# A change to a kernel

A Trainium2 kernel in raw Bass. Each change is traced through the code before it is run; then its result is given, and at the end why.

## The inputs

From the reference program:

~~~python
D_MODEL = 1024
BATCH = 1
SEQ = 512
DEPTH = 2
MEM_LEN = 256
GRID_W = 64
CHUNK = 128
Q_BLOCK = 128
EPS = 1e-6
GM_GROUPS = 4
GM_GROUP_DIM = 128
GM_WIDTH = GM_GROUPS * GM_GROUP_DIM
HEAD_DIM = 64
N_Q_HEADS = 8
N_KV_HEADS = 2
Q_PER_KV = N_Q_HEADS // N_KV_HEADS
ATT_WIDTH = N_Q_HEADS * HEAD_DIM
KV_WIDTH = N_KV_HEADS * HEAD_DIM
ROPE_THETA = 10000.0
MIX_WIDTH = GM_WIDTH + ATT_WIDTH
IN_WIDTH = 2 * GM_WIDTH + ATT_WIDTH + 2 * KV_WIDTH
SPLITS = (GM_WIDTH, 2 * GM_WIDTH, 2 * GM_WIDTH + ATT_WIDTH, 2 * GM_WIDTH + ATT_WIDTH + KV_WIDTH)
X_HEADS = 4
X_HEAD_DIM = D_MODEL // X_HEADS
N_EXPERTS = 16
EC_FACTOR = 2
EXPERT_FF = 1024
PLE_DIM = 256
N_EVEN = (DEPTH + 1) // 2
N_ODD = DEPTH // 2
RWKV_HEADS = 8
RWKV_HEAD_DIM = 64
RWKV_WIDTH = RWKV_HEADS * RWKV_HEAD_DIM
DECAY_RANK = 64
ICLR_RANK = 64
GATE_RANK = 128
RWKV_SHIFT_COLS = 3 * RWKV_WIDTH + DECAY_RANK + ICLR_RANK
RWKV_COLS = RWKV_SHIFT_COLS + GATE_RANK
RWKV_GN_EPS = 64e-5
HYENA_COLS = 3 * HYENA_WIDTH
def setup_inputs(seed=0):
    out = dict(first_inputs(seed))
    for name, value in second_inputs(seed + 1).items():
        if name != "x":
            out[name + "_2"] = value
    return out
def setup_inputs(seed=0):
    import zlib
    import numpy as np
    out = dict(_drawn_inputs(seed))
    spreads = {}
    factors = {'xattn_norm_g': 4.101,
     'mem_norm_g': 3.825,
     'rwkv_w_up_2': 2.758,
     'rwkv_a0_2': 6.008,
     'rwkv_ln_w_2': 8.0,
     'rwkv_ln_b_2': 8.0,
     'hy_f_freq_2': 2.73,
     'na_norm_2': 8.0,
     'na_q_g_2': 8.0,
     'na_k_g_2': 8.0,
     'na_rpb_2': 8.0,
     'ffn_norm_2': 4.071,
     'ffn_conv_b_2': 4.104,
     'ple_norm_2': 150.154}
    for name, (base, spread) in spreads.items():
        noise = np.random.default_rng([zlib.crc32(name.encode()), seed]).standard_normal(out[name].shape)
        drawn = base * np.exp(spread * noise) if base else spread * noise
        out[name] = jnp.asarray(drawn.astype(out[name].dtype))
    for name, factor in factors.items():
        out[name] = (out[name] * factor).astype(out[name].dtype)
    return out
~~~

## The kernel

This version passes the check below. Parts that the changes do not touch are left out, as marked.

~~~python
import math
from contextlib import ExitStack, contextmanager
import numpy as np
# ... lines 4 to 9 stand in the diff
AX_X = mybir.AxisListType.X
P = 128
T = 512
D = 1024
KT = D // P
TT = T // P
BANK = 512
EPS = 1e-6
GRID_W = 64
MEM = 256
HEAD = 64
HALF = 64
# ... lines 22 to 24 left out
FF = 2816
FT = FF // P
# ... lines 27 to 30 left out
RING = 4
SLOT_COLS = 512
class Ring:
    def __init__(self, nc, ctx, pieces):
        self.tile = ctx.enter_context(nc.sbuf_tensor("weight_ring", [P, RING, KT, SLOT_COLS], F32))
        self.landed = [ctx.enter_context(nc.semaphore(f"weights_landed{i}")) for i in range(RING)]
        self.used = ctx.enter_context(nc.semaphore("weights_used"))
        self.pieces = pieces
        self.issued = 0
        self.fed = 0
        self.taken = 0
    def feed(self, sp, n):
        self.fed += n
        while self.issued < min(len(self.pieces), self.fed + RING):
            i = self.issued
            if i >= RING:
                sp.wait_ge(self.used, i - RING + 1)
            src = self.pieces[i]
            rows, cols = src.shape
# ... lines 50 to 67 stand in the diff
        out = [ctx.enter_context(nc.semaphore(s)) for s in sems]
        with nc.Block(no_gpsimd_drain=True) as block:
            yield block, out
        for s in out:
            nc.sync.sem_clear(s)
def linker(eng, sem):
    count = [0]
    def link(ins):
        count[0] += 1
        ins.then_inc(sem, 1)
        eng.wait_ge(sem, count[0])
        return ins
    return link
def col_pieces(w, rows, cols, step=SLOT_COLS):
    out = []
    for c in range(0, cols, step):
# ... lines 84 to 150 stand in the diff
    last = [max(i for i, (g, _) in enumerate(tiles) if g == gg) for gg in range(len(groups))]
    with ExitStack() as ctx:
        sq = K.sbuf(ctx, "squares", [P, 4, n_tok])
        root = K.sbuf(ctx, "roots", [P, 2, n_tok])
        block, (sq_ready, summed, root_ready, rinv_ready, scaled) = ctx.enter_context(stage(
            nc, "squares_ready", "squares_summed", "roots_ready", "inverse_roots_ready", "scaled"))
        @block.gpsimd
        def _(pool):
            for i, (g, t) in enumerate(tiles):
                if i >= 4:
                    pool.wait_ge(summed, i - 3)
                pool.tensor_tensor(sq[:, i % 4, :], src[:, t, 0:n_tok], src[:, t, 0:n_tok], ALU.mult)\
                    .then_inc(sq_ready, 1)
# ... lines 164 to 172 left out
        def _(act):
            for g in range(len(groups)):
                act.wait_ge(summed, last[g] + 1)
                if g >= 2:
                    act.wait_ge(scaled, last[g - 2] + 1)
                act.activation(root[:, g % 2, :], K.psum[:, g % 2, 0:n_tok], ACT.Sqrt,
                               bias=K.eps[:, 0:1] if eps is None else eps, scale=inv_n).then_inc(root_ready, 1)
# ... lines 180 to 189 left out
def norm(K, src, dst, gain):
    rms(K, src, lambda t: dst[:, t, :], [list(range(KT))], K.ones, 1.0 / D, lambda t: gain[:, t:t + 1])
def attention(K, heads, n_keys, q_of, k_of, v_of, out_of, scale, window=False):
    nc = K.nc
    n_k, n_s, n_d, base = heads["k_pieces"], n_keys // P, heads["d_pieces"], heads["out_base"]
    width = heads["d_width"]
    nh = heads["n"]
    n = nh * TT
    with ExitStack() as ctx:
# ... lines 199 to 212 left out
        def _(sp):
            K.ring.feed(sp, 0)
            if window:
# ... lines 216 to 218 left out
                for h in range(nh):
                    if h >= 2:
                        sp.wait_ge(exp_done, TT * (h - 1))
                    for odd in range(2):
                        src = bass.AP(tensor=pad.tensor, offset=pad.offset + (h * n_dr + 1 - odd) * wide,
                                      ap=[[1, GRID_W], [wide, 14], [1, GRID_W]])
                        sp.dma_start(table[HALF * odd:HALF * odd + HALF, h % 2], src).then_inc((landed0, landed1)[h % 2], 16)
# ... lines 226 to 258 left out
        def keep(dve, h):
            for d in range(n_d):
                dve.wait_ge(out_ready, n_d * h + d + 1)
                p0 = base(h)
                src = K.psum[p0:p0 + width, 4 + (h % 2) * n_d + d, :]
                if window:
                    src = src.rearrange("p (r c) -> p r c", c=GRID_W)[:, :, ::-1]
                dve.tensor_copy(out_of(h, d), src).then_inc(out_kept, 1)
        @block.vector
        def _(dve):
            link = linker(dve, dlink)
            for i in range(n):
                b = i % 2
                dve.wait_ge(scores, i + 1)
                src = ps_s(i)
                if window:
# ... lines 275 to 279 left out
                    src = scored[:, b, :]
                link(dve.reduce_max(st[:, b, 0:1], src, AX_X))
                dve.tensor_scalar(st[:, b, 1:2], st[:, b, 0:1], -scale, None, ALU.mult).then_inc(nmax_ready, 1)
# ... lines 283 to 290 left out
        def _(act):
            def copy(i):
# ... lines 293 to 298 left out
            for i in range(n):
# ... lines 300 to 302 left out
                src = scored[:, i % 2, :] if window else ps_s(i)
# ... lines 304 to 308 left out
        if window:
            @block.gpsimd
            def _(pool):
                pool.wait_ge(mask_landed, 16)
                for h in range(nh):
                    pool.wait_ge((landed0, landed1)[h % 2], 32 * (h // 2 + 1))
                    pool.tensor_scalar(table[:, h % 2], table[:, h % 2], 1.0 / scale, None, ALU.mult).then_inc(bias_scaled, 1)
                    pool.wait_ge(bias_scaled, h + 1)
                    pool.tensor_tensor(table[:, h % 2], table[:, h % 2],
                                       mask[:, :].unsqueeze(1).to_broadcast([P, 14, GRID_W]), ALU.add)\
# ... lines 319 to 324 stand in the diff
    linear(K, src, D, [feature(), feature()], add_to_residual(K), lambda i: "dve")
def rope(K, qk, tiles):
    nc = K.nc
    with ExitStack() as ctx:
        tab = K.sbuf(ctx, "rope_tables", [P, 2, T])
        part = K.sbuf(ctx, "rope_parts", [P, 2, T])
        block, (landed, swapped, link_s) = ctx.enter_context(stage(nc, "rope_landed", "swapped", "dve_link"))
        @block.sync
        def _(sp):
            sp.dma_start(tab[:, :, :], K.dram["rope"].rearrange("(a p) t -> p a t", p=P)).then_inc(landed, 16)
            K.ring.feed(sp, 0)
        @block.tensor
        def _(pe):
            for i, t in enumerate(tiles):
                pe.matmul(K.psum[:, i, :], K.swap, qk[:, t, :], start=True, stop=True).then_inc(swapped, 1)
# ... lines 340 to 348 left out
def spatial_gate(K, l, u, v, cols):
    nc = K.nc
    with ExitStack() as ctx:
# ... lines 352 to 356 left out
        block, (landed, normed, alink, mixed, dlink, root) = ctx.enter_context(stage(
            nc, "gate_landed", "v_normed", "act_link", "mixed_ready", "dve_link", "roots_ready"))
        @block.sync
        def _(sp):
            sp.dma_start(ws[:, :, :], K.dram["gm_w_s"][l].rearrange("j (g i) -> j g i", g=4)).then_inc(landed, 16)
            src = K.dram["gm_b_s"][l:l + 1, :].to_broadcast([P, 512])
            sp.dma_start(bs[:, :, :], src.rearrange("p (g i) -> p g i", g=4)).then_inc(landed, 16)
            K.ring.feed(sp, 0)
        @block.scalar
        def _(act):
            link = linker(act, alink)
            for t in range(TT):
                link(act.activation(sq[:, :], v[:, t, :], ACT.Square, accum_out=st[:, 0, t:t + 1]))
            act.activation(st[:, 1, :], st[:, 0, :], ACT.Sqrt, bias=K.eps[:, 0:1], scale=1.0 / 512)\
                .then_inc(root, 1)
# ... lines 372 to 381 left out
        def _(dve):
# ... lines 383 to 388 left out
            for g in range(4):
                dve.wait_ge(mixed, g + 1)
                link(dve.tensor_scalar(mix[:, :], K.psum[:, g, :], cols[:, g:g + 1], None, ALU.mult))
                link(dve.tensor_tensor(mix[:, :].rearrange("p (n i) -> p n i", n=TT),
                                       mix[:, :].rearrange("p (n i) -> p n i", n=TT),
                                       bs[:, g:g + 1, :].to_broadcast([P, TT, P]), ALU.add))
                link(dve.tensor_tensor(u[:, g, :], u[:, g, :], mix[:, :], ALU.mult))
def mixer(K, l):
# ... lines 397 to 405 stand in the diff
            norm(K, K.x, h, c("mix_norm_g", KT))
            with ExitStack() as short:
                v = K.sbuf(short, "v", [P, TT, 512])
# ... lines 409 to 436 stand in the diff
    with ExitStack() as ctx:
        q = K.sbuf(ctx, "q", [P, KT, T])
        k = K.sbuf(ctx, "k", [P, KT, MEM])
        v = K.sbuf(ctx, "v", [P, MEM // P, D])
        o = K.sbuf(ctx, "o", [P, KT, T])
        norm(K, K.x, o, K.cols("xattn_norm_g", l, KT))
        linear(K, o, D, [feature(), feature()],
               lambda i, eng, ps, link: eng.copy(q[:, i, :], ps) if i % 2 else eng.tensor_copy(q[:, i, :], ps),
               lambda i: "act" if i % 2 else "dve")
        def evac(i, eng, ps, link):
# ... lines 447 to 456 stand in the diff
                  v_of=lambda h_, d, s: v[:, s, (2 * h_ + d) * P:(2 * h_ + d + 1) * P],
                  out_of=lambda h_, d: o[:, 2 * h_ + d, :], scale=(D // 4) ** -0.5)
        project_back(K, o)
def choose(K, l, h, gather, scatter, affT_out=None):
# ... lines 461 to 474 left out
        block, (landed, logits, nmax, exps, affs, turned, kept, dlink, picked, spread, tables) = ctx.enter_context(stage(
            nc, "router_landed", "logits_ready", "neg_max_ready", "exp_done", "affinities_ready", "affinities_turned",
            "affinities_kept", "dve_link", "chosen_ready", "chosen_spread", "tables_made"))
        @block.sync
        def _(sp):
            sp.dma_start(wr[:, :, :], K.dram["w_router"][l].rearrange("p (k e) -> p k e", e=NE)).then_inc(landed, 16)
            sp.dma_start(sel[:, :], K.dram["row_selectors"]).then_inc(landed, 16)
            K.ring.feed(sp, 0)
        @block.gpsimd
        def _(pool):
            pool.iota(tok_id[:, :], [[P, TT]], base=0, channel_multiplier=1,
                      allow_small_or_imprecise_dtypes=True).then_inc(tables, 1)
            pool.iota(tok_row[:, :], [[1, T]], base=0, channel_multiplier=0,
                      allow_small_or_imprecise_dtypes=True).then_inc(tables, 1)
# ... lines 489 to 511 left out
        def _(act):
            act.wait_ge(nmax, 1)
            for t in range(TT):
                act.activation(aff[:, t, :], K.psum[:, 0, t * NE:(t + 1) * NE], ACT.Exp, bias=st[:, 1, t:t + 1],
                               accum_out=st[:, 2, t:t + 1]).then_inc(exps, 1)
# ... lines 517 to 545 left out
def pick_tokens(K, h, gather, xs):
    nc = K.nc
    with ExitStack() as ctx:
        ht = K.sbuf(ctx, "h_by_token", [P, TT, D])
        block, (turned, kept, picked, copied, acopied) = ctx.enter_context(stage(
            nc, "h_turned", "h_kept", "tokens_picked", "copied_dve", "copied_act"))
        @block.sync
        def _(sp):
            K.ring.feed(sp, 0)
        @block.tensor
        def _(pe):
# ... lines 557 to 563 left out
            for i in range(2 * KT):
                half, k = divmod(i, KT)
# ... lines 566 to 582 left out
        def _(dve):
            for i in range(0, 2 * KT, 2):
                dve.wait_ge(picked, i + 1)
                dve.tensor_copy(xs[:, i % KT, (i // KT) * 512:(i // KT + 1) * 512], K.psum[:, 2 + i % 6, :])\
                    .then_inc(copied, 1)
def run_experts(K, xs, ys):
    nc, ring = K.nc, K.ring
    NE = N_EXPERTS
    with ExitStack() as ctx:
# ... lines 592 to 594 left out
        first = ring.fed
        block, (gate_kept, hid_ready, turned, hidT_kept, y_kept) = ctx.enter_context(stage(
            nc, "gate_kept", "hidden_ready", "hidden_turned", "hidden_t_kept", "y_kept"))
        piece = lambda e, j: first + 6 * e + j + 1
        @block.sync
        def _(sp):
            ring.feed(sp, 6 * NE)
# ... lines 602 to 665 left out
        def _(sp):
            K.ring.feed(sp, 0)
        @block.tensor
        def _(pe):
            for d in range(KT):
                for p in range(N_EXPERTS // 2):
                    ins = pe.matmul(K.psum[:, d, :], ys[:, p, d * P:(d + 1) * P], scatter[:, p, :],
                                    start=p == 0, stop=p == N_EXPERTS // 2 - 1)
                ins.then_inc(ready, 1)
        @block.vector
        def _(dve):
            for d in range(KT):
                dve.wait_ge(ready, d + 1)
                dve.tensor_tensor(K.x[:, d, :], K.psum[:, d, :], K.x[:, d, :], ALU.add).then_inc(added, 1)
# ... lines 680 to 710 left out
        def _(sp):
            K.ring.feed(sp, 0)
# ... lines 713 to 723 left out
        def _(act):
            act.activation(sg[:, :], z[:, 13, :], ACT.Sigmoid).then_inc(alink, 1)
            for d in range(2):
                act.wait_ge(mixed, d + 1)
                act.activation(wa[0:HALF, d, :], wa[0:HALF, d, :], ACT.Tanh).then_inc(alink, 1)
def rwkv_operands(K, hp, d, z, wa, lora, w, free, eC, bonus):
    nc = K.nc
    col = lambda name, l=0, n=4: K.cols(name, l, n)[:, hp:hp + 1]
    mu = K.cols("rwkv_mu_2", d, 13)
    with ExitStack() as ctx:
        block, (dlink, proj, gates, ssum, root, csum, exps, bon, made) = ctx.enter_context(stage(
            nc, "dve_link", "low_rank_ready", "gates_ready", "square_sums", "roots_ready", "decay_sums_ready",
            "exps_ready", "bonus_ready", "products_made"))
# ... lines 737 to 739 left out
        def _(sp):
            K.ring.feed(sp, 0)
# ... lines 742 to 822 left out
        def _(sp):
            K.ring.feed(sp, 0)
# ... lines 825 to 844 left out
        def _(act):
            for i in range(3):
                for d in range(2):
                    act.wait_ge(ready, 2 * i + d + 1)
                    act.activation(w[d][:, ops[i][0], :], K.psum[:, 2 * i + d, :], ACT.Copy,
                                   scale=-1.0 if i == 2 else 1.0).then_inc(akept, 1)
# ... lines 851 to 879 left out
        def _(sp):
            K.ring.feed(sp, 0)
# ... lines 882 to 928 left out
def rwkv_states(K, w, eC, y):
    nc = K.nc
    with ExitStack() as ctx:
        w1 = K.sbuf(ctx, "state_reads", [P, 2, HALF])
        state = K.sbuf(ctx, "states", [P, 2, 2, HALF])
        block, (zeroed, w1_ready, w1_kept, sa_ready, sa_kept, s_ready, s_kept, y_ready, y_link) = ctx.enter_context(stage(
            nc, "states_zeroed", "w1_ready", "w1_kept", "sa_ready", "sa_kept", "s_ready", "s_kept", "y_ready", "y_link"))
        order = [list(range(NCH)), list(range(NCH - 1, -1, -1))]
        @block.sync
        def _(sp):
            K.ring.feed(sp, 0)
        @block.gpsimd
        def _(pool):
            pool.memset(state[:, :, :, :], 0.0).then_inc(zeroed, 1)
# ... lines 943 to 948 left out
        def _(pe):
            rows = lambda h: slice(HALF * h, HALF * h + HALF)
            at = lambda d, step: slice(order[d][step] * HALF, (order[d][step] + 1) * HALF)
# ... lines 952 to 1017 left out
        def _(sp):
            K.ring.feed(sp, 0)
# ... lines 1020 to 1060 left out
        K.resets = K.sbuf(ctx, "chunk_resets", [P, T])
# ... lines 1062 to 1072 left out
            def _(pool):
                pool.memset(K.resets[:, :], 1.0).then_inc(made, 1)
                pool.wait_ge(made, 1)
                pool.memset(chunks(K.resets[:, :])[:, :, 0:1], 0.0).then_inc(made, 1)
                pool.wait_ge(made, 2)
# ... lines 1078 to 1090 left out
def conv3(dve, link, out, ps, w, b, last=True):
    link(dve.tensor_scalar(out, ps, w[1], b, ALU.mult, ALU.add))
    link(dve.scalar_tensor_tensor(out=out[:, 1:T], in0=ps[:, 0:T - 1], scalar=w[0], in1=out[:, 1:T],
                                  op0=ALU.mult, op1=ALU.add))
# ... lines 1095 to 1103 left out
        block, (landed, product, reduced, sines, dlink) = ctx.enter_context(stage(
            nc, "filter_landed", "product_ready", "argument_reduced", "sine_ready", "dve_link"))
# ... lines 1106 to 1138 left out
        def _(act):
            for i in range(3):
                act.wait_ge(reduced, i + 1)
                act.activation(hid[:, :], arg[:, :], ACT.Sin).then_inc(sines, 1)
# ... lines 1143 to 1148 left out
        block, (landed, product, decayed, squared, summed, total, root, dlink) = ctx.enter_context(stage(
            nc, "landed", "taps_ready", "taps_decayed", "taps_squared", "squares_summed", "total_ready", "root_ready",
            "dve_link"))
        @block.sync
        def _(sp):
            sp.dma_start(w4[:, :, :], K.dram["hy_f_w4_2"].rearrange("f (a c) -> f a c", a=2)).then_inc(landed, 16)
            sp.dma_start(decay[:, :, :], K.dram["decay"].rearrange("(t p) c -> p t c", p=P)).then_inc(landed, 16)
            K.ring.feed(sp, 0)
# ... lines 1157 to 1192 left out
def tokens_first(K, src, dst):
    with stage(K.nc, "turned", "kept") as (block, (turned, kept)):
        @block.sync
        def _(sp):
            K.ring.feed(sp, 0)
        @block.tensor
        def _(pe):
            for t in range(TT):
                for c in range(4):
                    ins = pe.transpose(K.psum[:, t, c * P:(c + 1) * P], src[:, c, t * P:(t + 1) * P], K.ident)
                ins.then_inc(turned, 1)
        @block.scalar
        def _(act):
            for t in range(TT):
                act.wait_ge(turned, t + 1)
                act.copy(dst[:, t, :], K.psum[:, t, :]).then_inc(kept, 1)
def spectra(K, tab, taps, st, scale, ks, ss):
    with stage(K.nc, "spectrum_ready", "kept_dve", "kept_act", "tables_landed") as (block, (ready, kept, akept, landed)):
        @block.sync
        def _(sp):
            for a in range(2):
                sp.dma_start(tab[:, a], K.dram["dft"][a].rearrange("(t p) f -> p t f", p=P)).then_inc(landed, 16)
            K.ring.feed(sp, 0)
        @block.tensor
        def _(pe):
            pe.wait_ge(landed, 32)
            for f in range(TT):
                for a in range(2):
                    for b, src in enumerate((taps, st)):
# ... lines 1222 to 1228 left out
                        ins.then_inc(ready, 1)
        @block.vector
        def _(dve):
            for j in range(2 * TT):
                dve.wait_ge(ready, 2 * j + 1)
                dve.tensor_tensor(ks[:, j % 2, j // 2, :], K.psum[:, 2 * j % 8, :], scale[:, :], ALU.mult).then_inc(kept, 1)
        @block.scalar
        def _(act):
            for j in range(2 * TT):
                act.wait_ge(ready, 2 * j + 2)
                act.copy(ss[:, j % 2, j // 2, :], K.psum[:, (2 * j + 1) % 8, :]).then_inc(akept, 1)
def filtered(K, tab, ks, ss, tmp, sv, x0, out):
    with stage(K.nc, "dve_link", "landed", "product_made", "signal_ready") as (block, (dlink, landed, made, ready)):
        @block.sync
        def _(sp):
            for a in range(2):
                sp.dma_start(tab[:, a], K.dram["idft"][a].rearrange("(f p) t -> p f t", p=P)).then_inc(landed, 16)
            K.ring.feed(sp, 0)
        @block.vector
        def _(dve):
            link = linker(dve, dlink)
            for f in range(TT):
# ... lines 1251 to 1256 left out
                dve.tensor_tensor(si, tmp[:, 0, :], tmp[:, 1, :], ALU.subtract).then_inc(made, 1)
                dve.wait_ge(made, f + 1)
            for c in range(4):
                dve.wait_ge(ready, c + 1)
# ... lines 1261 to 1264 left out
        def _(pe):
            pe.wait_ge(landed, 32)
            for f in range(TT):
                pe.wait_ge(made, f + 1)
                for c in range(4):
# ... lines 1270 to 1272 left out
                    if f == TT - 1:
                        ins.then_inc(ready, 1)
def hyena(K, u):
    nc = K.nc
    x0, x1, v = u[:, 0:4, :], u[:, 4:8, :], u[:, 8:12, :]
    with ExitStack() as ctx:
        taps = K.sbuf(ctx, "taps", [P, 8, 512])
        scale = K.sbuf(ctx, "filter_scale", [P, 512])
# ... lines 1281 to 1286 left out
            def _(dve):
                dve.tensor_tensor(v, v, x1, ALU.mult).then_inc(gated, 1)
# ... lines 1289 to 1291 left out
        ks = K.sbuf(ctx, "filter_spectrum", [P, 2, TT, 512])
        ss = K.sbuf(ctx, "signal_spectrum", [P, 2, TT, 512])
        spectra(K, tab, taps, st, scale, ks, ss)
        filtered(K, tab, ks, ss, taps, v, x0, lambda c: x1[:, c, :])
def conv_ffn(K, l):
    nc, ring = K.nc, K.ring
    with ExitStack() as ctx:
        hidden = K.sbuf(ctx, "ffn_hidden", [P, FT, T])
# ... lines 1300 to 1362 stand in the diff
    with ExitStack() as ctx:
        p = K.sbuf(ctx, "p", [P, 2, T])
        g = K.sbuf(ctx, "gate", [P, KT, T])
        h = K.sbuf(ctx, "h", [P, KT, T])
        with stage(nc, "landed") as (block, (landed,)):
            @block.sync
            def _(sp):
                sp.dma_start(p[:, :, :], K.dram["p_2"][l].rearrange("(k p) t -> p k t", p=P)).then_inc(landed, 16)
                K.ring.feed(sp, 0)
                sp.wait_ge(landed, 16)
# ... lines 1373 to 1375 left out
        def evac(i, dve, ps, link):
            link(dve.tensor_tensor(g[:, i, :], ps, g[:, i, :], ALU.mult))
            return dve.tensor_tensor(K.x[:, i, :], K.x[:, i, :], g[:, i, :], ALU.add)
        linear(K, p, 256, [feature(), feature()], evac, lambda i: "dve")
# ... lines 1380 to 1391 stand in the diff
                    grid = lambda a: a.rearrange("p (r c) -> p r c", c=GRID_W)
# ... lines 1393 to 1412 stand in the diff
        ya = K.sbuf(ctx, "rwkv_out", [P, 4, T])
        with ExitStack() as inner:
            z = K.sbuf(inner, "z_rwkv", [P, 14, T])
            with ExitStack() as short:
# ... lines 1417 to 1440 left out
def column_layout():
    at, out = 0, {}
# ... lines 1443 to 1455 left out
def build(nc, dram, out):
    K = Core()
    K.nc, K.dram = nc, dram
    layout, n_cols = column_layout()
    with ExitStack() as ctx:
        K.psum = ctx.enter_context(nc.psum_tensor("psum", [P, 8, BANK], F32))
        K.x = ctx.enter_context(nc.sbuf_tensor("x", [P, KT, T], F32))
        const = ctx.enter_context(nc.sbuf_tensor("constants", [P, N_CONST * P], F32))
        cols = ctx.enter_context(nc.sbuf_tensor("columns", [P, n_cols], F32))
        eps = ctx.enter_context(nc.sbuf_tensor("eps", [P, 4], F32))
        K.ident, K.ones, K.ones_head, K.swap = (const[:, i * P:(i + 1) * P] for i in range(4))
        K.const = const
        K.eps = eps
        def column(name, l, n):
            at, per = layout[name]
            return cols[:, at + l * per:at + l * per + n]
        K.cols = column
        stored = ctx.enter_context(nc.semaphore("result_stored"))
        K.ring = Ring(nc, ctx, weight_pieces(dram))
        with stage(nc, "landed", "made") as (block, (landed, made)):
# ... lines 1476 to 1483 left out
            def _(pool):
                for i, v in enumerate((EPS, GN_EPS, 0.0, 1e-12)):
                    pool.memset(eps[:, i:i + 1], v).then_inc(made, 1)
                pool.wait_ge(made, 4)
        with nc.sbuf_tensor("memory", [P, KT, MEM], F32) as mem:
            K.mem = mem
            with stage(nc, "landed") as (block, (landed,)):
                @block.sync
                def _(sp):
                    sp.dma_start(mem[:, :, :], dram["mem"].rearrange("(k p) t -> p k t", p=P)).then_inc(landed, 16)
                    sp.wait_ge(landed, 16)
# ... lines 1495 to 1504 left out
            def _(sp):
                sp.dma_start(out.rearrange("(k p) t -> p k t", p=P), K.x[:, :, :]).then_inc(stored, 16)
                sp.wait_ge(stored, 16)
def weight_pieces(dram):
# ... lines 1509 to 1518 left out
    out += col_pieces(dram["mix_w_in_2"][0][:, 0:1792], D, 1792)
    out += col_pieces(dram["mix_w_in_2"][0][:, 1792:3328], D, 1536)
    out += col_pieces(dram["mix_w_out_2"][0], D, D)
    for l in range(2):
        if l == 1:
# ... lines 1524 to 1530 stand in the diff
N_CONST = 10
def constants():
    c = np.zeros((P, N_CONST, P), np.float32)
    i = np.arange(P)
# ... lines 1535 to 1545 left out
def rope_tables():
    rows = T // GRID_W
    row = np.repeat(np.arange(rows, dtype=np.float32), GRID_W)
    col = np.tile(np.arange(GRID_W, dtype=np.float32), rows)
# ... lines 1550 to 1555 left out
def hyena_tables():
# ... lines 1557 to 1561 left out
    lo, hi = math.log(1e-2) / 1.5, math.log(1e-2) / 0.3
# ... lines 1563 to 1570 left out
def layouts(a):
# ... lines 1572 to 1583 left out
    cols = np.zeros((P, n_cols), np.float32)
    def put(name, l, v):
        at, n = layout[name]
# ... lines 1587 to 1642 left out
def kernel(**inputs):
# ... lines 1644 to 1646 left out
    arrays, dram = {}, {}
    for name, a in layouts({k: np.asarray(v) for k, v in inputs.items()}).items():
        a = np.ascontiguousarray(a)
        arrays[f"in_{name}"] = a
        dram[name] = nc.dram_tensor(f"in_{name}", a.shape, mybir.dt.from_np(a.dtype), kind="ExternalInput").ap()
# ... lines 1652 to 1655 left out
~~~

## The check

Each version is built for the chip and then run in the instruction-level simulator with its race detector on. The run must end, and the outputs must be finite and agree with the reference within bounds. A version can fail by a data race, a semaphore race, a deadlock, NaN or inf, wrong values, a read of memory that it has not written, or a refusal by the build. The simulator fills memory that was never written with NaN and refuses most reads of bytes that still belong to an earlier tile.

## Change 1, to the kernel above

~~~diff
--- before.py
+++ after.py
@@ -4,6 +4,7 @@
 import concourse.bass as bass
 from concourse import mybir
 F32 = mybir.dt.float32
+F32R = mybir.dt.float32r
 U32 = mybir.dt.uint32
 ALU = mybir.AluOpType
 ACT = mybir.ActivationFunctionType
@@ -50,18 +51,18 @@
             dst = self.tile[:, i % RING, 0:rows // P, 0:cols]
             sp.dma_start(dst, src.rearrange("(k p) n -> p k n", p=P)).then_inc(self.landed[i % RING], 16)
             self.issued += 1
-    def take(self, pe):
+    def take(self, eng):
         i = self.taken
         self.taken += 1
-        pe.wait_ge(self.landed[i % RING], 16 * (i // RING + 1))
+        eng.wait_ge(self.landed[i % RING], 16 * (i // RING + 1))
         return self.tile[:, i % RING]
     def done(self, ins):
         ins.then_inc(self.used, 1)
 class Core:
     made = 0
-    def sbuf(self, ctx, name, shape):
+    def sbuf(self, ctx, name, shape, dtype=F32):
         self.made += 1
-        return ctx.enter_context(self.nc.sbuf_tensor(f"{name}_{self.made}", shape, F32))
+        return ctx.enter_context(self.nc.sbuf_tensor(f"{name}_{self.made}", shape, dtype))
 @contextmanager
 def stage(nc, *sems):
     with ExitStack() as ctx:
@@ -84,67 +85,143 @@
         for r in range(0, rows, KT * P):
             out.append(w[r:min(r + KT * P, rows), c:min(c + step, cols)])
     return out
-def linear(K, src, rows, outs_of, evac, engine, n_tok=T):
-    nc, ring = K.nc, K.ring
-    tile_of = src if callable(src) else lambda k: src[:, k, :]
-    kcs = [range(r, min(r + KT, rows // P)) for r in range(0, rows // P, KT)]
-    flat = [o for outs in outs_of for o in outs]
-    n = len(flat)
-    eng_of = [engine(i) for i in range(n)]
-    ordinal = [sum(e == eng_of[i] for e in eng_of[:i]) + 1 for i in range(n)]
-    where = [(g, j) for g, outs in enumerate(outs_of) for j in range(len(outs))]
-    first_piece = ring.fed
-    with stage(nc, "product_ready", "emptied_act", "emptied_dve", "dve_link", "act_link") as (block, (
-            ready, em_act, em_dve, dlink, alink)):
+class SplitProducts:
+    SEMS = ("source_hi_ready", "source_lo_ready", "weights_hi_ready", "weights_lo_ready", "product_ready")
+    def __init__(self, K, ctx, src, rows, outs_of, n_tok=T, width=P, bufs=4):
+        self.K, self.ring, self.n_tok, self.bufs, self.rows = K, K.ring, n_tok, bufs, rows
+        self.tile_of = src if callable(src) else lambda k: src[:, k, :]
+        nk = min(KT, rows // P)
+        self.xhi = K.sbuf(ctx, "source_hi", [P, nk, n_tok], F32R)
+        self.xlo = K.sbuf(ctx, "source_lo", [P, nk, n_tok], F32R)
+        self.whi = K.sbuf(ctx, "weights_hi", [P, bufs, nk, width], F32R)
+        self.wlo = K.sbuf(ctx, "weights_lo", [P, bufs, nk, width], F32R)
+        self.flat = [o for outs in outs_of for o in outs]
+        self.n_chunks = -(-rows // D)
+        self.n_pieces = len(outs_of) * self.n_chunks
+        self.first_piece = K.ring.fed
+        self.units = []
+        self.whole_at = {}
+        made = piece = 0
+        for c in range(self.n_chunks):
+            ks = range(c * KT, min((c + 1) * KT, rows // P))
+            i = 0
+            for outs in outs_of:
+                starts = sorted({o[1] // width * width for o in outs})
+                for c0 in starts:
+                    mine = [i + j for j, o in enumerate(outs) if c0 <= o[1] < c0 + width]
+                    made += len(mine)
+                    cols = max(self.flat[j][1] + self.flat[j][2] for j in mine) - c0
+                    self.units.append((c, ks, piece, c0, cols, mine, c0 == starts[-1], made))
+                    for m, j in enumerate(mine):
+                        self.whole_at[j] = made - len(mine) + m + 1
+                i += len(outs)
+                piece += 1
+    def sems(self, s):
+        self.src_hi, self.src_lo, self.w_hi, self.w_lo, self.ready = s
+    def whole(self, eng, i):
+        eng.wait_ge(self.ready, self.whole_at[i])
+    def finished(self, eng, u):
+        eng.wait_ge(self.ready, self.units[u][-1])
+    def split_weights(self, eng, u, hi):
+        _, ks, piece, c0, cols, _, last, _ = self.units[u]
+        if hi and (u == 0 or self.units[u - 1][2] != piece):
+            self.ring.take(eng)
+        if u >= self.bufs:
+            self.finished(eng, u - self.bufs)
+        raw = self.ring.tile[:, (self.first_piece + piece) % RING, 0:len(ks), c0:c0 + cols]
+        to_hi, to_lo = (w[:, u % self.bufs, 0:len(ks), 0:cols] for w in (self.whi, self.wlo))
+        if hi:
+            eng.copy(to_hi, raw).then_inc(self.w_hi, 1)
+        else:
+            eng.wait_ge(self.w_hi, u + 1)
+            ins = eng.tensor_tensor(to_lo, raw, to_hi.bitcast(F32), ALU.subtract)
+            if last:
+                self.ring.done(ins)
+            else:
+                ins.then_inc(self.w_lo, 1)
+    def split_source(self, eng, u, hi):
+        ks = self.units[u][1]
+        if u:
+            self.finished(eng, u - 1)
+        for k in ks:
+            j = k - ks[0]
+            src = self.tile_of(k)[:, 0:self.n_tok]
+            if hi:
+                eng.copy(self.xhi[:, j, :], src).then_inc(self.src_hi, 1)
+            else:
+                eng.wait_ge(self.src_hi, k + 1)
+                eng.tensor_tensor(self.xlo[:, j, :], src, self.xhi[:, j, :].bitcast(F32), ALU.subtract)\
+                    .then_inc(self.src_lo, 1)
+    def split(self, eng, hi, after):
+        n = len(self.units)
+        self.split_weights(eng, 0, hi)
+        for u in range(n):
+            if u == 0 or self.units[u][0] != self.units[u - 1][0]:
+                self.split_source(eng, u, hi)
+            for v in (range(1, self.bufs) if u == 0 else [u + self.bufs - 1]):
+                if v < n:
+                    self.split_weights(eng, v, hi)
+            if self.units[u][0] == self.n_chunks - 1:
+                after(u)
+    def multiply(self, pe, bank_free):
+        for u, (c, ks, piece, c0, cols, outs, last, _) in enumerate(self.units):
+            if last:
+                pe.wait_ge(self.ring.used, self.first_piece + piece + 1)
+            else:
+                pe.wait_ge(self.w_lo, sum(not x[6] for x in self.units[:u + 1]))
+            for i in outs:
+                feat, col, n, tok = self.flat[i]
+                if c == 0:
+                    bank_free(i)
+                for k in ks:
+                    j = k - ks[0]
+                    if i == outs[0] and (u == 0 or self.units[u - 1][0] != c):
+                        pe.wait_ge(self.src_lo, k + 1)
+                    w = [a[:, u % self.bufs, j, col - c0:col - c0 + n] for a in (self.whi, self.wlo)]
+                    if feat:
+                        ps = self.K.psum[:, i % 8, 0:self.n_tok]
+                        x = [a[:, j, :] for a in (self.xhi, self.xlo)]
+                        passes = ((w[0], x[0]), (w[0], x[1]), (w[1], x[0]))
+                    else:
+                        ps = self.K.psum[:, i % 8, 0:n]
+                        x = [a[:, j, tok * P:(tok + 1) * P] for a in (self.xhi, self.xlo)]
+                        passes = ((x[0], w[0]), (x[0], w[1]), (x[1], w[0]))
+                    for m, (a, b) in enumerate(passes):
+                        ins = pe.matmul(ps, a, b, start=k == 0 and m == 0, stop=k == self.rows // P - 1 and m == 2)
+                ins.then_inc(self.ready, 1)
+def linear(K, src, rows, outs_of, evac, engine, n_tok=T, width=P, bufs=4):
+    nc = K.nc
+    with ExitStack() as ctx:
+        S = SplitProducts(K, ctx, src, rows, outs_of, n_tok, width, bufs)
+        eng_of = [engine(i) for i in range(len(S.flat))]
+        ordinal = [sum(e == eng_of[i] for e in eng_of[:i]) + 1 for i in range(len(S.flat))]
+        block, sems = ctx.enter_context(stage(nc, *S.SEMS, "emptied_act", "emptied_dve", "act_link", "dve_link"))
+        S.sems(sems[:5])
+        em_act, em_dve, alink, dlink = sems[5:]
         emptied = {"act": em_act, "dve": em_dve}
         @block.sync
         def _(sp):
-            ring.feed(sp, len(outs_of) * len(kcs))
-        @block.tensor
-        def _(pe):
-            base = 0
-            for outs in outs_of:
-                for c, ks in enumerate(kcs):
-                    w = ring.take(pe)
-                    for j, (feat, c0, cols, tok) in enumerate(outs):
-                        i = base + j
-                        if c == 0 and i >= 8:
-                            pe.wait_ge(emptied[eng_of[i - 8]], ordinal[i - 8])
-                        for k in ks:
-                            wk = w[:, k - ks[0], c0:c0 + cols]
-                            start, stop = k == 0, k == rows // P - 1
-                            if feat:
-                                ps = K.psum[:, i % 8, 0:n_tok]
-                                ins = pe.matmul(ps, wk, tile_of(k)[:, 0:n_tok], start=start, stop=stop)
-                            else:
-                                ps = K.psum[:, i % 8, 0:cols]
-                                ins = pe.matmul(ps, tile_of(k)[:, tok * P:(tok + 1) * P], wk, start=start, stop=stop)
-                        if c == len(kcs) - 1 and j < len(outs) - 1:
-                            ins.then_inc(ready, 1)
-                    ring.done(ins)
-                base += len(outs)
-        def whole(eng, i):
-            g, j = where[i]
-            if j == len(outs_of[g]) - 1:
-                eng.wait_ge(ring.used, first_piece + (g + 1) * len(kcs))
-            else:
-                eng.wait_ge(ready, i + 1 - g)
+            K.ring.feed(sp, S.n_pieces)
+        @block.tensor
+        def _(pe):
+            def bank_free(i):
+                if i >= 8:
+                    pe.wait_ge(emptied[eng_of[i - 8]], ordinal[i - 8])
+            S.multiply(pe, bank_free)
+        def empty(name, eng, link):
+            def after(u):
+                for i in S.units[u][5]:
+                    if eng_of[i] == name:
+                        S.whole(eng, i)
+                        feat, _, cols, _ = S.flat[i]
+                        evac(i, eng, K.psum[:, i % 8, 0:(n_tok if feat else cols)], link).then_inc(emptied[name], 1)
+            return after
         @block.scalar
         def _(act):
-            link = linker(act, alink)
-            for i in range(n):
-                if eng_of[i] == "act":
-                    whole(act, i)
-                    feat, c0, cols, tok = flat[i]
-                    evac(i, act, K.psum[:, i % 8, 0:(n_tok if feat else cols)], link).then_inc(em_act, 1)
-        @block.vector
-        def _(dve):
-            link = linker(dve, dlink)
-            for i in range(n):
-                if eng_of[i] == "dve":
-                    whole(dve, i)
-                    feat, c0, cols, tok = flat[i]
-                    evac(i, dve, K.psum[:, i % 8, 0:(n_tok if feat else cols)], link).then_inc(em_dve, 1)
+            S.split(act, True, empty("act", act, linker(act, alink)))
+        @block.vector
+        def _(dve):
+            S.split(dve, False, empty("dve", dve, linker(dve, dlink)))
 def rms(K, src, dst, groups, ones, inv_n, gain, n_tok=T, eps=None, scale=None):
     nc = K.nc
     tiles = [(g, t) for g, ts in enumerate(groups) for t in ts]
@@ -319,6 +396,8 @@
                         .then_inc(bias_ready, 1)
 def feature(cols=SLOT_COLS):
     return [(True, c, P, 0) for c in range(0, cols, P)]
+def by_token(n):
+    return [(False, c, 256, t) for c in range(0, SLOT_COLS, 256) for t in range(n)]
 def add_to_residual(K):
     return lambda i, dve, ps, link: dve.tensor_tensor(K.x[:, i, :], ps, K.x[:, i, :], ALU.add)
 def project_back(K, src):
@@ -397,9 +476,9 @@
     nc = K.nc
     c = lambda name, n: K.cols(name, l, n)
     with ExitStack() as ctx:
-        merged = K.sbuf(ctx, "merged", [P, KT, T])
+        h = K.sbuf(ctx, "h", [P, KT, T])
+        merged = lambda k: h[:, (k + 4) % KT, :]
         with ExitStack() as inner:
-            h = K.sbuf(inner, "h", [P, KT, T])
             u = K.sbuf(inner, "u", [P, 4, T])
             qk = K.sbuf(inner, "qk", [P, 5, T])
             vv = K.sbuf(inner, "vv", [P, TT, P])
@@ -409,28 +488,28 @@
                 def evac(i, eng, ps, link):
                     if i < 4:
                         return eng.activation(u[:, i, :], ps, ACT.Gelu_apprx_tanh)
-                    if i < 8:
-                        return eng.activation(v[:, i - 4, :], ps, ACT.Gelu_apprx_tanh)
-                    if i < 13:
-                        return eng.tensor_copy(qk[:, i - 8, :], ps)
-                    return eng.tensor_copy(vv[:, i - 13, :], ps)
-                linear(K, h, D, [feature(), [(False, 0, 512, t) for t in range(TT)], feature(),
+                    if i < 12:
+                        half, t = divmod(i - 4, TT)
+                        return eng.activation(v[:, t, half * 256:half * 256 + 256], ps, ACT.Gelu_apprx_tanh)
+                    if i < 17:
+                        return eng.tensor_copy(qk[:, i - 12, :], ps)
+                    return eng.tensor_copy(vv[:, i - 17, :], ps)
+                linear(K, h, D, [feature(), by_token(TT), feature(),
                                  [(True, 0, P, 0)] + [(False, P, P, t) for t in range(TT)]],
-                       evac, lambda i: "act" if i < 8 else "dve")
+                       evac, lambda i: "act" if i < 12 else "dve", width=256, bufs=2)
                 spatial_gate(K, l, u, v, c("gm_v_norm_g", 4))
             rms(K, qk, lambda t: qk[:, t, :], [[t] for t in range(5)], K.ones_head, 1.0 / HEAD,
                 lambda t: c("q_norm_g", 1) if t < 4 else c("k_norm_g", 1))
             rope(K, qk, range(5))
-            at = h
             rows = lambda h_: slice(HALF * (h_ % 2), HALF * (h_ % 2) + HALF)
             attention(K, dict(n=8, k_pieces=1, d_pieces=1, d_width=HEAD, out_base=lambda h_: HALF * (h_ % 2)), T,
                       q_of=lambda h_, k, qt: qk[rows(h_), h_ // 2, qt * P:(qt + 1) * P],
                       k_of=lambda h_, k: qk[rows(h_), 4, :],
                       v_of=lambda h_, d, s: vv[:, s, rows(h_)],
-                      out_of=lambda h_, d: at[rows(h_), h_ // 2, :], scale=HEAD ** -0.5)
+                      out_of=lambda h_, d: h[rows(h_), h_ // 2, :], scale=HEAD ** -0.5)
             g0, g1 = c("branch_norm_g0", 4), c("branch_norm_g1", 4)
-            rms(K, u, lambda t: merged[:, t, :], [[0, 1, 2, 3]], K.ones, 1.0 / 512, lambda t: g0[:, t:t + 1])
-            rms(K, at, lambda t: merged[:, 4 + t, :], [[0, 1, 2, 3]], K.ones, 1.0 / 512, lambda t: g1[:, t:t + 1])
+            rms(K, u, lambda t: merged(t), [[0, 1, 2, 3]], K.ones, 1.0 / 512, lambda t: g0[:, t:t + 1])
+            rms(K, h, lambda t: merged(4 + t), [[0, 1, 2, 3]], K.ones, 1.0 / 512, lambda t: g1[:, t:t + 1])
         project_back(K, merged)
 def cross_attention(K, l):
     nc = K.nc
@@ -447,10 +526,11 @@
             cp = eng.copy if i % 2 else eng.tensor_copy
             if i < KT:
                 return cp(k[:, i, :], ps)
-            half, t = divmod(i - KT, MEM // P)
-            return cp(v[:, t, half * 512:(half + 1) * 512], ps)
-        toks = [(False, 0, 512, t) for t in range(MEM // P)]
-        linear(K, K.mem, D, [feature(), feature(), toks, toks], evac, lambda i: "act" if i % 2 else "dve", n_tok=MEM)
+            quarter, t = divmod(i - KT, MEM // P)
+            return cp(v[:, t, quarter * 256:quarter * 256 + 256], ps)
+        toks = by_token(MEM // P)
+        linear(K, K.mem, D, [feature(), feature(), toks, toks], evac, lambda i: "act" if i % 2 else "dve", n_tok=MEM,
+               width=256, bufs=2)
         attention(K, dict(n=4, k_pieces=2, d_pieces=2, d_width=P, out_base=lambda h_: 0), MEM,
                   q_of=lambda h_, k_, qt: q[:, 2 * h_ + k_, qt * P:(qt + 1) * P],
                   k_of=lambda h_, k_: k[:, 2 * h_ + k_, :],
@@ -1300,63 +1380,55 @@
         with ExitStack() as inner:
             h = K.sbuf(inner, "h", [P, KT, T])
             norm(K, K.x, h, K.cols("ffn_norm_2", l, KT))
-            c = K.sbuf(inner, "convolved", [P, 8, T])
-            first = ring.fed
+            c = h
             n = FT // 2
             w = [K.cols("ffn_conv_w_2", 3 * l + i, 2 * FT) for i in range(3)]
             b = K.cols("ffn_conv_b_2", l, 2 * FT)
-            block, (ready, centred, conv_done, gelu_done, multiplied, dlink) = inner.enter_context(stage(
-                nc, "product_ready", "centred", "convolved", "gelu_done", "multiplied", "dve_link"))
+            S = SplitProducts(K, inner, h, D, [feature()] * n, bufs=2)
+            block, sems = inner.enter_context(stage(
+                nc, *S.SEMS, "centred", "convolved", "gelu_done", "multiplied", "dve_link"))
+            S.sems(sems[:5])
+            centred, conv_done, gelu_done, multiplied, dlink = sems[5:]
             @block.sync
             def _(sp):
                 ring.feed(sp, n)
             @block.tensor
             def _(pe):
-                for g in range(n):
-                    wt = ring.take(pe)
-                    for j in range(4):
-                        i = 4 * g + j
-                        if i >= 8:
-                            pe.wait_ge(conv_done, i - 7)
-                        for k in range(KT):
-                            ins = pe.matmul(K.psum[:, i % 8, :], wt[:, k, j * P:(j + 1) * P], h[:, k, :],
-                                            start=k == 0, stop=k == KT - 1)
-                        if j < 3:
-                            ins.then_inc(ready, 1)
-                    ring.done(ins)
-            def whole(eng, g, j):
-                eng.wait_ge(*((ready, 3 * g + j + 1) if j < 3 else (ring.used, first + g + 1)))
+                def bank_free(i):
+                    if i >= 8:
+                        pe.wait_ge(conv_done, i - 7)
+                S.multiply(pe, bank_free)
             @block.scalar
             def _(act):
-                for g in range(n):
-                    for j in range(4):
-                        i = 4 * g + j
-                        whole(act, g, j)
-                        if g >= 2:
-                            act.wait_ge(multiplied, 2 * (g - 1))
-                        act.activation(c[:, i % 8, :], K.psum[:, i % 8, :], ACT.Identity, bias=b[:, i:i + 1],
-                                       scale=w[1][:, i:i + 1]).then_inc(centred, 1)
-                    act.wait_ge(conv_done, 4 * g + 2)
-                    for j in range(2):
-                        s = c[:, (4 * g + j) % 8, :]
+                def after(i):
+                    g, j = divmod(i, 4)
+                    S.whole(act, i)
+                    if g >= 2:
+                        act.wait_ge(multiplied, 2 * (g - 1))
+                    act.activation(c[:, i % 8, :], K.psum[:, i % 8, :], ACT.Identity, bias=b[:, i:i + 1],
+                                   scale=w[1][:, i:i + 1]).then_inc(centred, 1)
+                    if j >= 2:
+                        act.wait_ge(conv_done, i - 1)
+                        s = c[:, (i - 2) % 8, :]
                         act.activation(s, s, ACT.Gelu_apprx_tanh).then_inc(gelu_done, 1)
+                S.split(act, True, after)
             @block.vector
             def _(dve):
                 link = linker(dve, dlink)
-                for g in range(n):
-                    for j in range(4):
-                        i = 4 * g + j
-                        o, ps = c[:, i % 8, :], K.psum[:, i % 8, :]
-                        dve.wait_ge(centred, i + 1)
-                        link(dve.scalar_tensor_tensor(out=o[:, 1:T], in0=ps[:, 0:T - 1], scalar=w[0][:, i:i + 1],
-                                                      in1=o[:, 1:T], op0=ALU.mult, op1=ALU.add))
-                        dve.scalar_tensor_tensor(out=o[:, 0:T - 1], in0=ps[:, 1:T], scalar=w[2][:, i:i + 1],
-                                                 in1=o[:, 0:T - 1], op0=ALU.mult, op1=ALU.add).then_inc(conv_done, 1)
-                    dve.wait_ge(conv_done, 4 * g + 4)
-                    dve.wait_ge(gelu_done, 2 * g + 2)
-                    for j in range(2):
-                        dve.tensor_tensor(hidden[:, 2 * g + j, :], c[:, (4 * g + j) % 8, :], c[:, (4 * g + 2 + j) % 8, :],
+                def after(i):
+                    g, j = divmod(i, 4)
+                    o, ps = c[:, i % 8, :], K.psum[:, i % 8, :]
+                    dve.wait_ge(centred, i + 1)
+                    link(dve.scalar_tensor_tensor(out=o[:, 1:T], in0=ps[:, 0:T - 1], scalar=w[0][:, i:i + 1],
+                                                  in1=o[:, 1:T], op0=ALU.mult, op1=ALU.add))
+                    dve.scalar_tensor_tensor(out=o[:, 0:T - 1], in0=ps[:, 1:T], scalar=w[2][:, i:i + 1],
+                                             in1=o[:, 0:T - 1], op0=ALU.mult, op1=ALU.add).then_inc(conv_done, 1)
+                    if j >= 2:
+                        dve.wait_ge(conv_done, i + 1)
+                        dve.wait_ge(gelu_done, 2 * g + j - 1)
+                        dve.tensor_tensor(hidden[:, 2 * g + j - 2, :], c[:, (i - 2) % 8, :], c[:, i % 8, :],
                                           ALU.mult).then_inc(multiplied, 1)
+                S.split(dve, False, after)
         linear(K, hidden, FF, [feature(), feature()], add_to_residual(K), lambda i: "dve")
 def layer_embedding(K, l):
     nc = K.nc
@@ -1380,12 +1452,12 @@
 def neighbourhood(K):
     nc = K.nc
     with ExitStack() as ctx:
-        o = K.sbuf(ctx, "o", [P, KT, T])
+        q = K.sbuf(ctx, "q", [P, KT, T])
         with ExitStack() as inner:
-            q = K.sbuf(inner, "q", [P, KT, T])
             k = K.sbuf(inner, "k", [P, KT, T])
             v = K.sbuf(inner, "v", [P, TT, D])
-            norm(K, K.x, o, K.cols("na_norm_2", 0, KT))
+            h = v[:, :, :].rearrange("p t (a b) -> p (t a) b", b=T)
+            norm(K, K.x, h, K.cols("na_norm_2", 0, KT))
             def evac(i, eng, ps, link):
                 cp = eng.copy if i % 2 else eng.tensor_copy
                 if i < KT:
@@ -1393,20 +1465,21 @@
                     return cp(grid(q[:, i, :])[:, :, ::-1], grid(ps))
                 if i < 2 * KT:
                     return cp(k[:, i - KT, :], ps)
-                half, t = divmod(i - 2 * KT, TT)
-                return cp(v[:, t, half * 512:(half + 1) * 512], ps)
-            toks = [(False, 0, 512, t) for t in range(TT)]
-            linear(K, o, D, [feature()] * 4 + [toks] * 2, evac, lambda i: "act" if i % 2 else "dve")
+                quarter, t = divmod(i - 2 * KT, TT)
+                return cp(v[:, t, quarter * 256:quarter * 256 + 256], ps)
+            linear(K, h, D, [feature()] * 4 + [by_token(TT)] * 2, evac, lambda i: "act" if i % 2 else "dve",
+                   width=256, bufs=2)
             each = [[t] for t in range(KT)]
             rms(K, q, lambda t: q[:, t, :], each, K.ones_head, 1.0 / HEAD, lambda t: K.cols("na_q_g_2", 0, 1))
             rms(K, k, lambda t: k[:, t, :], each, K.ones_head, 1.0 / HEAD, lambda t: K.cols("na_k_g_2", 0, 1))
             rows = lambda h: slice(HALF * (h % 2), HALF * (h % 2) + HALF)
+            o = K.sbuf(inner, "o", [P, KT, T])
             attention(K, dict(n=16, k_pieces=1, d_pieces=1, d_width=HEAD, out_base=lambda h: HALF * (h % 2)), T,
                       q_of=lambda h, k_, qt: q[rows(h), h // 2, qt * P:(qt + 1) * P],
                       k_of=lambda h, k_: k[rows(h), h // 2, :],
                       v_of=lambda h, d, s: v[:, s, h * HEAD:(h + 1) * HEAD],
                       out_of=lambda h, d: o[rows(h), h // 2, :], scale=HEAD ** -0.5, window=True)
-        project_back(K, o)
+            project_back(K, o)
 def second_block(K):
     nc = K.nc
     with ExitStack() as ctx:
@@ -1524,7 +1597,8 @@
             out += col_pieces(dram["na_w_qkv_2"][0], D, 3 * D)
             out += col_pieces(dram["na_w_out_2"][0], D, D)
         out += col_pieces(dram["ffn_w_up_2"][l], D, 2 * FF)
-        out += col_pieces(dram["ffn_w_down_2"][l], FF, D)
+        for r in range(0, FF, D):
+            out += col_pieces(dram["ffn_w_down_2"][l][r:min(r + D, FF)], min(D, FF - r), D)
         out += col_pieces(dram["ple_w_gate_2"][l], D, D)
         out += col_pieces(dram["ple_w_proj_2"][l], 256, D)
     return out
~~~

### Trace

1. Inventory, in diff order.
 - Adds `F32R`. `Ring.take` takes any engine and `Core.sbuf` takes a dtype.
 - `linear` is rebuilt on `SplitProducts`: tiles `source_hi/lo` and `weights_hi/lo`, five new semaphores, three matmul passes per k-tile. `ring.done` moves from PE to DVE.
 - `by_token` emits 256-column outputs.
 - `mixer`: `h` and `merged` share one tile. Output indices change to 4/12/17, with `width=256, bufs=2`.
 - `cross_attention`: v arrives in quarters.
 - `conv_ffn`: `c = h`, `SplitProducts` with `bufs=2`, per-output `after`.
 - `neighbourhood`: `q` in `ctx`; `k`, `v`, `o` in `inner`; `h` is a view of `v`; `project_back` is indented into `inner`.
 - `weight_pieces`: the down projection is cut by rows first.

2. Weight ring. Can SP refill a slot while ACT still reads it? The `hi` copy on ACT increments `w_hi`. DVE does `eng.wait_ge(self.w_hi, u + 1)` before its subtraction, and the last unit of a piece does `self.ring.done(ins)`. So `used` rises after both reads of that unit. Earlier units of the piece are covered by the same chain, since VectorE's queue is strict FIFO by the Trainium skill's TensorE page and the ACT copies were each waited for. PE waits `used >= first_piece + piece + 1` for a last unit, and otherwise the count of non-last units on `w_lo`. For pieces of two units, unit 0 waits w_lo 1, unit 1 waits used first+1, unit 2 waits w_lo 2. The counts agree.

3. Reuse of `whi/wlo`. With bufs=4, unit 4 writes slot 0 after `finished(eng, 0)`, which is `ready` at unit 0's last output. PE raised it after reading, and PE had itself waited for DVE's read of `whi`. Closed for both writers. With bufs=2, unit 2 waits for unit 0 in the same way.

4. Source split over chunks in the down projection. FF=2816 gives 22 tiles, so chunks hold 8, 8 and 6. Outputs are 8, so units are 0-7, 8-15 and 16-23. At unit 8 both engines wait `finished(7)`, then write tiles 0-7 for k=8..15; `src_hi` reaches 16 and `src_lo` follows. PE waits `src_lo >= k+1` in the first output of each chunk. `start` is true only at k=0, m=0, and each output has its own bank, so no open group clears another. The pieces come as r=0, 1024, 2048 (768 rows), two column pieces each, which is the order of `piece`. Matches.

5. Can mixer's `linear` deadlock? Units hold outputs [0,1], [2,3], [4-7], [8-11], [12,13], [14,15], [16-20]. PE at output 8 waits `em_act >= 1`, given by ACT in `after(0)`, which needs only unit 0. ACT at u=1 waits `finished(0)` before splitting unit 2. PE at output 20 waits for output 12, DVE's ordinal 1, in `after(4)`; DVE reaches it after `finished(3)`. No cycle. The evac ranges are u 0-3, v 4-11, qk 12-16, vv 17-20, 21 outputs in all.

6. `merged = h[(k+4)%8]`. Attention writes h tiles 0-3. Branch 0 goes to tiles 4-7, and branch 1 rewrites 0-3 from 0-3 in place, the pattern the passing code already uses in `rms(K, qk, ...)`. All eight tiles are written before `project_back`.

7. `conv_ffn` with `c = h`. Does ACT overwrite h before DVE reads it for `xlo`? ACT's first write follows `S.whole(act, 0)`, and PE's output 0 waited `src_lo` 1 through 8, so every source read is done. For i=8, g=2 waits `multiplied >= 2`, which is all of g=0. At j=3 of g=0, DVE waits `gelu_done >= 2`; ACT gives that after `conv_done >= 2`. Both close. The same `src_lo` chain protects `v` in `neighbourhood`, where v is both source and late destination.

8. Space in `cross_attention` during the q product. Ring 4·8·512·4 = 65536; x 16384; constants 10·128·4 = 5120; memory 8192; q 16384, k 8192, v 8192, o 16384; split tiles 4·16384 = 65536. Sum 209920 bytes, plus eps 16 and columns. The SBUF page of the Trainium skill gives about 208 KiB usable, so about 2,900 bytes or about 720 columns remain. The layout is partly left out; the visible names suggest near 600, with `ffn_conv_w_2` at 264 and `ffn_conv_b_2` at 88. It appears to fit narrowly.

9. Space in mixer's input product: 65536+16384+5120+8192 + h 16384 + u 8192 + qk 10240 + vv 2048 + v 8192 + split 65536 = 205824 bytes, plus columns. Below the limit.

10. Space in `neighbourhood`. For qkv: ring, x and constants are 87040; q, k, v are 49152; the split with width=256, bufs=2 is 2·16384 + 2·(2·8·256·4 = 16384) = 65536. Sum 201728, which fits.
 Next, which tiles live at `project_back(K, o)`? It now stands inside `with ExitStack() as inner`, so k, v and o are not released, and q sits in the outer context. That is 4·16384 = 65536. `project_back` calls `linear` with the defaults `width=P, bufs=4`: sources 2·16384 and weights 2·(4·8·128·4) = 2·16384, again 65536.
 Total 87040 + 65536 + 65536 = 218112 bytes, 213 KiB, before columns and eps. That exceeds about 208 KiB by about 5 KiB with no unseen tile counted. The old nesting released q, k and v first, and the old `linear` allocated nothing.

11. Operands: ACT and DVE write F32R tiles in SBUF and PE reads both operands as F32R. DVE reads the hi part through `bitcast(F32)`, same width. The Trainium skill does not say more about how this dtype is rounded.

12. Weighing. The new waits trace without a race or a cycle. The excess in `neighbourhood` is independent of schedule and met while allocating, before any simulation. The remaining doubt is the exact allocator limit, since the lines that make `nc` are left out. The forecast is that the build refuses the kernel for lack of SBUF at the split tiles of the last projection in `neighbourhood`.

Verdict before the run: the build refuses it (chance of passing: 12 in 100).

### Result

The version was refused by the build.

~~~text
AssertionError: ran out of SBUF while allocating tensor weights_lo_252 (dt.float32r[128, 4, 8, 128]); need 16384B, have 8608B (base=220736, top=229344)
  line 404, in project_back: linear(K, src, D, [feature(), feature()], add_to_residual(K), lambda i: "dve")
  line 195, in linear: S = SplitProducts(K, ctx, src, rows, outs_of, n_tok, width, bufs)
  line 97, in __init__: self.wlo = K.sbuf(ctx, "weights_lo", [P, bufs, nk, width], F32R)
  line 65, in sbuf: return ctx.enter_context(self.nc.sbuf_tensor(f"{name}_{self.made}", shape, dtype))
~~~

## Trying a fix

Step 10 found this fault. The tensor `weights_lo_252` is the last split tile under `project_back(K, o)`: it needs 16384 bytes and 8608 remain (229344 - 220736). A repair must free 7776 bytes; two weight buffers in this call free 16384.

~~~diff
--- before.py
+++ after.py
@@ -1480,5 +1480,5 @@
                       v_of=lambda h, d, s: v[:, s, h * HEAD:(h + 1) * HEAD],
                       out_of=lambda h, d: o[rows(h), h // 2, :], scale=HEAD ** -0.5, window=True)
-            project_back(K, o)
+            linear(K, o, D, [feature(), feature()], add_to_residual(K), lambda i: "dve", bufs=2)
 def second_block(K):
     nc = K.nc
~~~

`weights_hi` and `weights_lo` shrink to 8192 bytes each, so the last tile ends at 220736, with 8608 left. Unit 2 reuses slot 0 after `finished(0)`, which needs only units 0 and 1, so no wait cycle appears. The later `conv_ffn` and `layer_embedding` allocations likely repeat sizes already built for layer 0. The main risk is a fault the refusal hid: nothing has yet simulated the F32R products or the new waits. Chance of passing: 77 in 100.

The patched version passed the check.

The run confirms that the build now fits and that the new waits and F32R products pass in the simulator; the patched version was not run on a chip. The patch cures the fault for the check. It gives up two of four weight buffers in this call, and `k` and `v` stay live. The forecast's "needs only units 0 and 1" is wrong: `finished(0)` needs unit 0 alone. No other place needed mending.

## Why change 1 failed

The deciding rule is that all tiles live at one moment must fit below the allocator's top; it comes from the message, and the SBUF page of the Trainium skill gives the size behind it. Before the change, leaving `inner` released tiles ahead of `project_back`, whose product needed no SBUF tiles of its own. Likely sums put `cross_attention` only 416 bytes below the limit, which explains why the build got past it.

On a chip. The build refuses this version, so no program exists and nothing reaches a chip.

The trace in hindsight. Steps 10 and 12 decided it, and they hold. One count in step 1 is wrong: of the five names in `SEMS`, `product_ready` stood in the old `linear` already, so four are new. The limit of about 208 KiB in steps 8 and 10 came from the SBUF page; the message's `top=229344` less a likely 16384 of scratch gives at most 212960. Step 8 guessed "near 600" columns from a layout that is left out. Step 6 leans on left-out `rms` lines and on single-tile groups, while the new call has a group of four. The refused build tested none of the ordering claims of steps 2 to 7; the patched version passed with them in place, which found no fault in them.

To carry over. When a shared helper such as `linear` starts to allocate SBUF, add up the live tiles in bytes at every call site, and look first at calls that the same change moves into a deeper `ExitStack`.
